# A change to a kernel

A Trainium2 kernel in Tile for eight cores. Each change is traced through the code before it is run; then its result is given, and at the end why.

## The inputs

From the reference program:

~~~python
D_MODEL = 1024
BATCH = 1
SEQ = 256
DEPTH = 1
DEC_BATCH = 1
DEC_SEQ = 512
PAST_LEN = 128
GRID_W = 64
MIX_WIDTH = D_MODEL
NA_HEADS = 8
NA_HEAD_DIM = 64
NA_WIDTH = NA_HEADS * NA_HEAD_DIM
NA_ROWS = 8
NA_COLS = 16
RET_HEADS = 4
RET_HEAD_DIM = 128
RET_WIDTH = RET_HEADS * RET_HEAD_DIM
RET_CHUNK = 128
ROPE_BASE = 10000.0
IN_COLS = 3 * NA_WIDTH + 4 * RET_WIDTH
PEER_HEADS = 8
PEER_QDIM = 256
PEER_HALF = PEER_QDIM // 2
N_KEYS = 128
N_EXPERTS = N_KEYS * N_KEYS
PEER_TOPK = 16
PEER_BLOCK = 128
EPS = 1e-6
kernel_name = 'hymba_na_retnet_peer_encoder'
_drawn_inputs = setup_float32
def setup_float32(seed: int = 0) -> dict:
    key = jax.random.key(0)
    ks = jax.random.split(key, 16)
    f32 = jnp.float32
    base = 1.0 - 2.0 ** (-5.0 - jnp.arange(RET_HEADS, dtype=f32))
    logit = jnp.log(base) - jnp.log1p(-base)
    return {
        'x_prompt': jax.random.normal(ks[0], (BATCH, SEQ, D_MODEL), f32),
        'x_sample': jax.random.normal(ks[1], (DEC_BATCH, DEC_SEQ, D_MODEL), f32),
        'norm1_g': 1.0 + 0.02 * jax.random.normal(ks[2], (DEPTH, D_MODEL), f32),
        'w_in': jax.random.normal(ks[3], (DEPTH, D_MODEL, IN_COLS), f32) * D_MODEL ** -0.5,
        'na_rpb': 0.1 * jax.random.normal(ks[4], (DEPTH, NA_HEADS, 2 * NA_ROWS - 1, 2 * NA_COLS - 1), f32),
        'ret_decay_fwd': logit[None, :] + 0.1 * jax.random.normal(ks[5], (DEPTH, RET_HEADS), f32),
        'ret_decay_bwd': logit[None, :] + 0.1 * jax.random.normal(ks[6], (DEPTH, RET_HEADS), f32),
        'ret_norm_g': 1.0 + 0.02 * jax.random.normal(ks[7], (DEPTH, RET_WIDTH), f32),
        'w_out': jax.random.normal(ks[8], (DEPTH, MIX_WIDTH, D_MODEL), f32) * MIX_WIDTH ** -0.5,
        'norm2_g': 1.0 + 0.02 * jax.random.normal(ks[9], (DEPTH, D_MODEL), f32),
        'peer_w_q': jax.random.normal(ks[10], (DEPTH, D_MODEL, PEER_HEADS * PEER_QDIM), f32) * D_MODEL ** -0.5,
        'peer_sub_keys': jax.random.normal(ks[11], (DEPTH, PEER_HEADS, 2, N_KEYS, PEER_HALF), f32) * PEER_HALF ** -0.5,
        'peer_u': jax.random.normal(ks[12], (DEPTH, N_EXPERTS, D_MODEL), f32) * D_MODEL ** -0.5,
        'peer_v': 0.5 * jax.random.normal(ks[13], (DEPTH, N_EXPERTS, D_MODEL), f32),
        'final_g': 1.0 + 0.02 * jax.random.normal(ks[14], (D_MODEL,), f32),
    }
def setup_float32(seed=0):
    import zlib
    import numpy as np
    out = dict(_drawn_inputs(seed))
    spreads = {}
    factors = {}
    for name, (base, spread) in spreads.items():
        noise = np.random.default_rng([zlib.crc32(name.encode()), seed]).standard_normal(out[name].shape)
        drawn = base * np.exp(spread * noise) if base else spread * noise
        out[name] = __import__('jax').numpy.asarray(drawn.astype(out[name].dtype))
    for name, factor in factors.items():
        out[name] = (out[name] * factor).astype(out[name].dtype)
    return out
def setup_inputs():
    return {k: jnp.asarray(v).astype(jnp.bfloat16) for k, v in setup_float32(0).items()}
~~~

## The kernel

This version passes the check below. Parts that the changes do not touch are left out, as marked.

~~~python
import math
import numpy as np
import concourse.bass as bass
from concourse import mybir
BF = mybir.dt.bfloat16
H = mybir.dt.float16
F32 = mybir.dt.float32
I16 = mybir.dt.int16
I32 = mybir.dt.int32
ACT = mybir.ActivationFunctionType
ALU = mybir.AluOpType
AX = mybir.AxisListType
GROUPS = [list(range(8))]
EPS = 1e-6
NEG = -30000.0
def input_shard_spec():
    chip = ("core_a", "core_b", "hbm")
    return {"peer_u": (None, chip, None), "peer_v": (None, chip, None)}
def _consts():
    inv = 1.0 / (10000.0 ** (np.arange(0, 128, 2, dtype=np.float64) / 128.0))
    pos = np.arange(512, dtype=np.float64)
    ang = np.concatenate([inv, inv])[:, None] * pos[None, :]
    cos = np.cos(ang)
    sin = np.sin(ang)
    sin[64:] *= -1.0
    rotq, diff = [], []
    p = np.arange(128)
    for par in range(2):
        qp = np.concatenate([32 * r + 16 * par + np.arange(16) for r in range(8)])
        qs = np.concatenate([64 * r + 32 * par + np.arange(32) for r in range(8)])
        idx = np.concatenate([qp, qs])
        rotq.append(np.concatenate([cos[:, idx], sin[:, idx]], axis=1))
        ms = np.arange(14) - 6
        ds = (64 * ms[:, None] + np.arange(32)[None, :] + 32 * par).reshape(-1)
        mp = np.arange(12) - 4
        dp = (32 * mp[:, None] + np.arange(16)[None, :] + 16 * par).reshape(-1)
        d = np.concatenate([ds, dp])[None, :] - p[:, None]
        diff.append(np.concatenate([np.maximum(d, 0), np.maximum(-d, 0)], axis=1))
    c = np.arange(64)
    cs = np.clip(c - 8, 0, 48)
    inside = (c[None, :] >= cs[:, None]) & (c[None, :] < cs[:, None] + 16)
    mask = np.where(inside, 0.0, NEG)
    mask = np.concatenate([mask, mask], axis=0)[::-1]
    main = np.concatenate(
        [np.eye(128), np.tile(np.arange(128.0)[None, :], (128, 1)), mask, np.eye(128)[::-1], cos, sin], axis=1
    )
    return (
        main.astype(np.float16),
        np.stack(rotq).astype(np.float16),
        np.stack(diff).astype(np.int16),
        np.tile(np.repeat(np.arange(128), 8).astype(np.float16)[None, :], (128, 1)),
    )
def kernel(tc, ins, outs):
    nc = tc.nc
    c_main, c_rotq, c_diff, c_iota8 = _consts()
    d_main = nc.inline_tensor(c_main, name="c_main")
    d_rotq = nc.inline_tensor(c_rotq, name="c_rotq")
    d_diff = nc.inline_tensor(c_diff, name="c_diff")
    d_iota8 = nc.inline_tensor(c_iota8, name="c_iota8")
    pid = nc.partition_id()
    head = pid // 2
    par = pid % 2
    xp, xs = ins["x_prompt"][0], ins["x_sample"][0]
    w_in = ins["w_in"][0].rearrange("(k p) c -> p k c", p=128)
    with (
        tc.sbuf_pool(name="keep", bufs=1) as keep,
        tc.psum_pool(name="psa", bufs=4) as psa,
        tc.psum_pool(name="psb", bufs=4) as psb,
    ):
        cm = keep.tile([128, 1472], H, name="cm")
        ident = cm[:, 0:128]
        flip = cm[:, 320:448]
        id32 = keep.tile([128, 128], F32, name="id32")
        iota32 = keep.tile([128, 128], I32, name="iota32")
        ut = keep.tile([128, 8, 2048], BF, name="ut", tag="ut")
        wq = keep.tile([128, 8, 2048], BF, name="wq", tag="wq")
        keysT = keep.tile([128, 2048], BF, name="keysT")
        fgb = keep.tile([96, 1024], BF, name="fgb")
        x2 = keep.tile([96, 1024], F32, name="x2")
        h2T = keep.tile([128, 8, 96], H, name="h2T")
        h2all = keep.tile([128, 8, 768], H, name="h2all", tag="h2all")
        cn = keep.tile([96, 1], F32, name="cn")
        mhalf = keep.tile([128, 8], F32, name="mhalf")
        nc.gpsimd.memset(mhalf[:], -0.5)
        def rsqrt(out, in_, n, scale):
            m = in_.shape[1]
            t = keep.tile([128, 8], F32, name="rs_t", tag="rs_t", bufs=4)
            nc.vector.tensor_scalar(t[0:n, 0:m], in_, scale, EPS, ALU.mult, ALU.add)
            nc.gpsimd.tensor_tensor(out, t[0:n, 0:m], mhalf[0:n, 0:m], ALU.pow)
        epst = keep.tile([128, 1], F32, name="epst")
        nc.gpsimd.memset(epst[:], EPS)
        def rsqrt_act(out, in_, p, scale):
            root = nc.scalar.activation(out, in_, ACT.Sqrt, scale=scale, bias=epst[p, :])
            nc.vector.reciprocal(out, out)
            return root
        def warm(rhs, lhsT, n):
            jp = psb.tile([128, 512], F32, name="jp", tag="b")
            for _ in range(n):
                nc.tensor.matmul(jp[0 : lhsT.shape[1], 0 : rhs.shape[1]], lhsT, rhs, start=True, stop=True)
        def after(ld, trig, why):
            tc.add_manual_dep(
                ld.ins,
                trig.ins.name,
                mybir.DependencyInfo(mybir.DependencyClass.Sync, mybir.DependencyReason.DATA),
                reason=why,
            )
        with tc.sbuf_pool(name="early", bufs=1) as ea:
            tab = ea.tile([128, 1], F32, name="tab")
            nc.scalar.activation(tab[:], epst[:], ACT.Sqrt)
            rp = ea.tile([16, 128], BF, name="rp")
            nc.vector.memset(rp[:], 0.0)
            nc.sync.dma_start(out=rp[1:16, 48:79], in_=ins["na_rpb"][0, bass.ds(pid, 1)].rearrange("a r c -> (a r) c"))
            xo = ea.tile([96, 1024], BF, name="xo")
            nc.scalar.dma_start(out=xo[32:96, :], in_=xs[bass.ds(pid * 64, 64), :])
            nc.sync.dma_start(out=xo[0:32, :], in_=xp[bass.ds(pid * 32, 32), :])
            g1b = ea.tile([96, 1024], BF, name="g1b")
            nc.sync.dma_start(out=g1b[:], in_=ins["norm1_g"][0:1, :].partition_broadcast(96))
            nc.sync.dma_start(out=cm[:, 0:448], in_=d_main[:, 0:448])
            dec = ea.tile([128, 2], BF, name="dec")
            nc.gpsimd.dma_start(out=dec[:, 0:1], in_=ins["ret_decay_fwd"][0:1, bass.ds(head, 1)].partition_broadcast(128))
            nc.gpsimd.dma_start(out=dec[:, 1:2], in_=ins["ret_decay_bwd"][0:1, bass.ds(head, 1)].partition_broadcast(128))
            ng = ea.tile([128, 1], BF, name="ng")
            nc.gpsimd.dma_start(out=ng[:], in_=ins["ret_norm_g"][0, bass.ds(head * 128, 128)].unsqueeze(1))
            d_rp = nc.dram_tensor("d_rp", [1, 16, 128], BF)
            nc.sync.dma_start(out=d_rp[0], in_=rp[:])
            w = ea.tile([128, 8, 704], BF, name="w")
            def load_na(s):
                return nc.sync.dma_start(out=w[:, :, 64 * s : 64 * s + 64], in_=w_in[:, :, bass.ds(512 * s + 64 * pid, 64)])
            def load_ret(j, s):
                return nc.sync.dma_start(
                    out=w[:, :, 192 + 128 * j : 320 + 128 * j],
                    in_=w_in[:, :, bass.ds(1536 + 512 * s + 128 * head, 128)],
                )
            load_na(0)
            load_na(1)
            load_ret(1, 1)
            t2 = ea.tile([128, 15, 64], BF, name="t2")
            rp_ap = d_rp[:, :, :]
            for half in range(2):
                nc.sync.dma_start(
                    out=t2[64 * half : 64 * half + 64, :, :],
                    in_=bass.AP(rp_ap.tensor, 128 * half, [[1, 64], [128, 15], [1, 64]]),
                )
            h1 = ea.tile([96, 1024], H, name="h1", tag="xh")
            h1T = ea.tile([128, 8, 96], H, name="h1T")
            hTs = [ea.tile([128, 8, 384], H, name=f"hT{hf}") for hf in range(2)]
            ssq = ea.tile([96, 2], F32, name="ssq")
            ssum = ea.tile([96, 1], F32, name="ssum")
            rstd = ea.tile([96, 1], F32, name="rstd")
            junk = ea.tile([96, 1024], BF, name="junk", tag="junk")
            xg = ea.tile([96, 1024], F32, name="xg", tag="pT512")
            nc.scalar.activation(junk[:, 0:512], xo[:, 0:512], ACT.Square, accum_out=ssq[:, 0:1])
            nc.vector.scalar_tensor_tensor(
                junk[:, 512:1024], xo[:, 512:1024], 1.0, xo[:, 512:1024], ALU.mult, ALU.mult, accum_out=ssq[:, 1:2]
            )
            nc.vector.tensor_tensor(ssum[:], ssq[:, 0:1], ssq[:, 1:2], ALU.add)
            rsqrt_act(rstd[:], ssum[:], slice(0, 96), 1.0 / 1024)
            for hf in range(2):
                hs = slice(hf * 512, (hf + 1) * 512)
                nc.vector.tensor_tensor(xg[:, hs], xo[:, hs], g1b[:, hs], ALU.mult)
            identb = ea.tile([96, 96], BF, name="identb")
            ones32 = ea.tile([96, 128], F32, name="ones32")
            onesb = ea.tile([128, 1], BF, name="onesb")
# ... lines 164 to 168 left out
            ptx = psb.tile([128, 8, 128], BF, name="ptx", tag="b")
            for k in range(8):
                nc.tensor.transpose(ptx[:, k, 0:96], xo[:, k * 128 : (k + 1) * 128], identb[:])
            for hf in range(2):
                pt = psb.tile([128, 8, 128], H, name="pt", tag="b")
                hs = slice(hf * 512, (hf + 1) * 512)
                nc.vector.tensor_scalar(h1[:, hs], xg[:, hs], rstd[:], None, ALU.mult)
                for k in range(4 * hf, 4 * hf + 4):
                    nc.tensor.transpose(pt[:, k, 0:96], h1[:, k * 128 : (k + 1) * 128], ident[0:96, 0:96])
                if hf == 0:
                    nc.scalar.copy(h1T[:, 0:4, :], pt[:, 0:4, 0:96])
                else:
                    h1_done = nc.vector.tensor_copy(h1T[:, 4:8, :], pt[:, 4:8, 0:96])
            xoT = ea.tile([128, 768], BF, name="xoT")
            s1 = ea.tile([96, 1], F32, name="s1")
            dg = ea.tile([96, 96], F32, name="dg")
            why = "behind the norm"
            after(nc.vector.tensor_copy(xoT[:].rearrange("p (k t) -> p k t", k=8), ptx[:, :, 0:96]), h1_done, why)
            after(nc.vector.tensor_scalar(s1[:], rstd[:], 1.0, None, ALU.min), h1_done, why)
            nc.vector.tensor_scalar(dg[:], id32[0:96, 0:96], s1[:], None, ALU.mult)
            warm(cm[:, 0:448], h1T[:, 3, :], 8)
            with tc.collective(replica_groups=GROUPS, shared_outs=[t[:] for t in hTs], sems=2) as cc:
                incs = [
# ... lines 192 to 199 left out
                for hf in range(2):
                    cc.wait_inc(cc.sems[hf], incs[hf], acquire=[hTs[hf][:]])
                trig0 = cc.last_trigger
            h4s = [t[:].rearrange("p r (k t) -> p r k t", k=4) for t in hTs]
            why = "loads behind the gather of the rows"
            after(nc.sync.dma_start(out=cm[:, 448:1472], in_=d_main[:, 448:1472]), h1_done, why)
            after(load_ret(2, 0), h1_done, why)
            rotq = ea.tile([128, 768], H, name="rotq")
            after(nc.sync.dma_start(out=rotq[:], in_=d_rotq[bass.ds(par, 1)].rearrange("a p c -> (a p) c")), h1_done, why)
            after(load_ret(3, 3), h1_done, why)
            diff = ea.tile([128, 1280], I16, name="diff")
            after(nc.sync.dma_start(out=diff[:], in_=d_diff[bass.ds(par, 1)].rearrange("a p c -> (a p) c")), h1_done, why)
            after(load_na(2), h1_done, why)
            after(load_ret(0, 2), h1_done, why)
            t2m = ea.tile([128, 15, 64], H, name="t2m")
            nc.vector.tensor_tensor(t2m[:], t2[:], cm[:, 256:320].unsqueeze(1).broadcast_to([128, 15, 64]), ALU.add)
            keys_rows = ins["peer_sub_keys"][0].rearrange("h s n c -> (h s n) c")
            after(nc.sync.dma_start_transpose(out=keysT[:].unsqueeze(1), in_=keys_rows), trig0, why)
            after(nc.sync.dma_start_transpose(out=ut[:, :, 0:256], in_=ins["peer_u"][0, 0:256, :]), trig0, why)
            wo = ea.tile([128, 8, 1024], BF, name="wo")
            wo_src = ins["w_out"][0].rearrange("(k p) d -> p k d", p=128)
            for k in range(2):
                after(nc.sync.dma_start(out=wo[:, 4 * k : 4 * k + 4, :], in_=wo_src[:, 4 * k : 4 * k + 4, :]), trig0, why)
            g2T = ea.tile([128, 8], BF, name="g2T")
            after(nc.sync.dma_start(out=g2T[:], in_=ins["norm2_g"][0].rearrange("(k p) -> p k", p=128)), trig0, why)
            wq_src = ins["peer_w_q"][0].rearrange("(k p) c -> p k c", p=128)
            def load_wq(c, trig):
                after(
                    nc.sync.dma_start(out=wq[:, :, c * 256 : (c + 1) * 256], in_=wq_src[:, :, c * 256 : (c + 1) * 256]),
                    trig,
                    "weights of the queries",
                )
            for c in range(3):
                load_wq(c, trig0)
            nd = ea.tile([128, 2], F32, name="nd")
            ab = ea.tile([128, 2], F32, name="ab")
            lg = ea.tile([128, 2], F32, name="lg")
            after(nc.vector.tensor_scalar(nd[:], dec[:], -1.0, None, ALU.mult), h1_done, "decays behind the norm")
            nc.vector.tensor_tensor(ab[:], nd[:], dec[:], ALU.max)
            nc.scalar.activation(ab[:], ab[:], ACT.Exp, scale=-1.0)
            nc.scalar.activation(ab[:], ab[:], ACT.Ln, bias=1.0)
            nc.scalar.activation(tab[:], ab[:, 0:1], ACT.Tanh)
            nc.vector.tensor_scalar(nd[:], dec[:], 0.0, None, ALU.min)
            nc.vector.tensor_tensor(lg[:], nd[:], ab[:], ALU.subtract)
            lsc = ea.tile([128, 1], F32, name="lsc")
            nc.vector.memset(lsc[:], -0.5 * math.log(128.0))
            ngh = ea.tile([128, 1], F32, name="ngh")
            after(nc.vector.tensor_scalar(ngh[:], ng[:], 0.5, None, ALU.mult), h1_done, "gain behind the norm")
            dmat = ea.tile([128, 640], H, name="dmat")
            dback = ea.tile([128, 640], H, name="dback")
            blocks = ((0, 256), (256, 512))
            def rows_of(k, t0):
                h = h4s[k // 4]
                return h[:, :, k % 4, 0:32] if t0 == 0 else h[:, :, k % 4, 32:96]
            hqp = ea.tile([128, 8, 8, 16], H, name="hqp")
            hqs = ea.tile([128, 8, 8, 32], H, name="hqs")
            hN = ea.tile([128, 8, 768], H, name="hN", tag="hN")
            for hf in range(2):
                ks = slice(4 * hf, 4 * hf + 4)
                h4 = h4s[hf]
                nc.vector.tensor_copy(hN[:, ks, 256:768].rearrange("p k (r t) -> p r k t", r=8), h4[:, :, :, 32:96])
                nc.gpsimd.tensor_copy(hN[:, ks, 0:256].rearrange("p k (r t) -> p r k t", r=8), h4[:, :, :, 0:32])
                nc.gpsimd.tensor_copy(hqp[:, ks], h4[:, :, :, bass.ds(par * 16, 16)].rearrange("p r k t -> p k r t"))
                nc.gpsimd.tensor_copy(hqs[:, ks], h4[:, :, :, bass.ds(par * 32 + 32, 32)].rearrange("p r k t -> p k r t"))
            send1 = ea.tile([128, 8, 144], H, name="send1")
            recv1 = ea.tile([128, 8, 144], H, name="recv1")
            nc.gpsimd.memset(send1[64:128, :, 0:96], 0.0)
            qT = ea.tile([64, 768], H, name="qT")
            kT = ea.tile([64, 768], H, name="kT")
            rkT = ea.tile([128, 768], H, name="rkT")
            rqT = ea.tile([128, 384], H, name="rqT")
            sg = ea.tile([128, 384], F32, name="sg")
            v = ea.tile([128, 6, 192], H, name="v")
            pTs = [ea.tile([128, tn // 128, tn], H, name="pT", tag=f"pT{tn}") for _, tn in blocks]
            sts = [ea.tile([128, 2, 128], H, name="st0"), ea.tile([128, 4, 256], H, name="st1")]
            mv = ea.tile([128, 3, 2], F32, name="mv")
            rr = ea.tile([128, 3], F32, name="rr")
            def bank():
                return psb.tile([128, 512], F32, name="psj", tag="b")
            def project(ps, c0, t0, tn, hf):
                for k in range(4 * hf, 4 * hf + 4):
                    mm = nc.tensor.matmul(ps[:, 0:tn], w[:, k, c0 : c0 + 128], rows_of(k, t0), start=k == 0, stop=k == 7)
                return mm
            def split_qk(ps, t0, tn):
                nc.scalar.mul(qT[:, t0 : t0 + tn], ps[0:64, 0:tn], 0.125)
                nc.vector.tensor_copy(kT[:, t0 : t0 + tn], ps[64:128, 0:tn])
            def rotate(out, ps, n, cos, sin):
                t0_ = ea.tile([128, 512], H, name="t0", tag="t0", bufs=2)
                t1 = ea.tile([128, 512], H, name="t1", tag="t1", bufs=2)
                t3 = ea.tile([128, 512], H, name="t3", tag="t3", bufs=2)
                nc.scalar.copy(t0_[:, 0:n], ps[:, 0:n])
                nc.vector.tensor_tensor(t3[0:64, 0:n], t0_[64:128, 0:n], sin[64:128], ALU.mult)
                nc.vector.tensor_tensor(t3[64:128, 0:n], t0_[0:64, 0:n], sin[0:64], ALU.mult)
                nc.vector.tensor_tensor(t1[:, 0:n], t0_[:, 0:n], cos, ALU.mult)
                return nc.vector.tensor_tensor(out, t1[:, 0:n], t3[:, 0:n], ALU.add)
            def rotate_rk(ps, t0, tn):
                rotate(rkT[:, t0 : t0 + tn], ps, tn, cm[:, 448 : 448 + tn], cm[:, 960 : 960 + tn])
            def project_q(ps, c0):
                for q, o, n in ((hqp, 0, 128), (hqs, 128, 256)):
                    for k in range(8):
                        nc.tensor.matmul(ps[:, o : o + n], w[:, k, c0 : c0 + 128], q[:, k, :, :], start=k == 0, stop=k == 7)
            def project_v(n):
                ps = bank()
                for k in range(8):
                    nc.tensor.matmul(ps[:, 0:192], hN[:, k, n * 128 : (n + 1) * 128], w[:, k, 128:320], start=k == 0, stop=k == 7)
                return nc.scalar.copy(v[:, n, :], ps[:, 0:192])
            def na_scores(t0, tn, a):
                rows = tn // 64
                s_ps = psa.tile([128, 512], F32, name="s_ps", tag="a")
                s0 = 7 - 2 * a
                bias = nc.tensor.matmul(s_ps[:, 0:tn], flip, t2m[:, s0 : s0 + rows, :].rearrange("p r c -> p (r c)"), start=True, stop=False)
                after(bias, half_done, "bias behind the first half")
                nc.tensor.matmul(s_ps[:, 0:tn], qT[:, t0 + a * 128 : t0 + (a + 1) * 128], kT[:, t0 : t0 + tn], start=False, stop=True)
                nm = ea.tile([128, 1], F32, name="nm", tag="nm", bufs=4)
                sm = ea.tile([128, 1], F32, name="sm", tag="sm", bufs=6)
                mx = nc.vector.tensor_reduce(nm[:], s_ps[:, 0:tn], AX.X, ALU.max, negate=True)
                pr = ea.tile([128, tn], H, name="pr", tag=f"pr{tn}", bufs=tn // 128)
                ex = nc.scalar.activation(pr[:, 0:tn], s_ps[:, 0:tn], ACT.Exp, bias=nm[:], accum_out=sm[:])
                return pr, sm, ex, mx
            def na_scale(tn, pr, sm, *_):
                nc.vector.reciprocal(sm[:], sm[:])
                return nc.vector.tensor_scalar(pr[:, 0:tn], pr[:, 0:tn], sm[:], None, ALU.mult)
            def na_probs(t0, tn, a, pr, sm, *_):
                nt = tn // 128
                pt = psb.tile([128, 8, 128], H, name="pt", tag="b")
                for kt in range(nt):
                    nc.tensor.transpose(pt[:, kt, :], pr[:, kt * 128 : (kt + 1) * 128], ident)
                (nc.vector.tensor_copy if t0 == 0 else nc.scalar.copy)(pTs[t0 // 256][:, 0:nt, a * 128 : (a + 1) * 128], pt[:, 0:nt, :])
            def na_out(t0, tn):
                nt = tn // 128
                o_ps = psa.tile([128, 512], F32, name="o_ps", tag="a")
                for kt in range(nt):
                    mm = nc.tensor.matmul(
                        o_ps[0:64, 0:tn], v[:, t0 // 128 + kt, 0:64], pTs[t0 // 256][:, kt, 0:tn], start=kt == 0, stop=kt == nt - 1
                    )
                c0 = 0 if t0 == 0 else 32
                nc.scalar.copy(send1[0:64, :, c0 : c0 + tn // 8], o_ps[0:64, 0:tn].rearrange("p (r i) -> p r i", r=8))
                return mm
            def ret_scores(t0, kt):
                q0, qn = (0, 128) if t0 == 0 else (128, 256)
                s_ps = psa.tile([128, 512], F32, name="s_ps", tag="a")
                nc.tensor.matmul(s_ps[:, 0:qn], rkT[:, t0 + kt * 128 : t0 + (kt + 1) * 128], rqT[:, q0 : q0 + qn], start=True, stop=True)
                off = 448 + 16 * (4 - 4 * kt) if t0 == 0 else 32 * (6 - 2 * kt)
                st = nc.vector.tensor_tensor(sts[t0 // 256][:, kt, 0:qn], s_ps[:, 0:qn], dmat[:, off : off + qn], ALU.mult)
                after(st, scaled, "decays behind the probabilities")
            def ret_out(t0):
                nk, nj, j0 = (2, 1, 0) if t0 == 0 else (4, 2, 1)
                st = sts[t0 // 256]
                o_ps = psa.tile([128, 512], F32, name="o_ps", tag="a")
# ... lines 349 to 357 left out
                for j in range(nj):
                    bs = ea.tile([128, 6], F32, name="bs", tag="bs", bufs=3)
# ... lines 360 to 362 left out
            def ret_norm(op, os_, rpt):
                rsqrt(rr[:], mv[:, :, 1], 128, 1.0)
                ocs = []
                for j, o in enumerate((op[:, 0:128], os_[:, 0:128], os_[:, 128:256])):
                    oc = ea.tile([128, 128], BF, name="oc", tag="oc", bufs=3)
                    nc.vector.tensor_scalar(oc[:], o, mv[:, j, 0:1], None, ALU.subtract)
                    ocs.append(oc)
                for j in range(3):
                    rd = ea.tile([128, 128], H, name="rd", tag="rd", bufs=3)
# ... lines 372 to 378 left out
            def ret_send(o, n, f0, f1, rpt):
                return nc.vector.scalar_tensor_tensor(
                    send1[:, :, f0:f1],
                    rpt[:, o : o + n].rearrange("p (r i) -> p r i", r=8),
                    ngh[:],
                    sg[:, o : o + n].rearrange("p (r i) -> p r i", r=8),
                    ALU.mult,
                    ALU.mult,
                )
# ... lines 388 to 399 left out
            rotate_rk(rkp, p0, pn)
            sp = [na_scores(s0_, sn, a) for a in range(2)]
            project(rks, 320, s0_, sn, 1)
            rotate_rk(rks, s0_, sn)
            sp += [na_scores(s0_, sn, a) for a in range(2, 4)]
            why = "decays behind the scores"
            after(nc.scalar.activation(dmat[:], diff[:, 0:640], ACT.Exp, bias=lsc[:], scale=lg[:, 0:1]), sp[1][2], why)
            after(nc.scalar.activation(dback[:], diff[:, 640:1280], ACT.Exp, scale=lg[:, 1:2]), sp[2][2], why)
            after(nc.vector.tensor_tensor(dmat[:], dmat[:], dback[:], ALU.mult), sp[3][3], why)
            ps = bank()
            project_q(ps, 448)
            rotate(rqT[:], ps, 384, rotq[:, 0:384], rotq[:, 384:768])
            for x in pp:
                na_scale(pn, *x)
            for x in sp:
                scaled = na_scale(sn, *x)
            ps = bank()
            project_q(ps, 576)
            nc.scalar.activation(sg[:], ps[:, 0:384], ACT.Tanh, scale=0.5)
            nc.vector.scalar_tensor_tensor(sg[:], sg[:], 1.0, ps[:, 0:384], ALU.add, ALU.mult)
            project_v(0)
            project_v(1)
# ... lines 422 to 427 left out
            with tc.collective(replica_groups=GROUPS, shared_outs=[recv1[:]], sems=1) as cc:
# ... lines 429 to 436 left out
                rpt = psb.tile([128, 512], F32, name="rpt", tag="b")
                on = ret_norm(op, os_, rpt)
                ret_send(0, 128, 96, 112, rpt)
                psx = psa.tile([128, 512], F32, name="psx", tag="a")
                nc.tensor.matmul(psx[:, 0:96], ones32[:], dg[:], start=True, stop=True)
                sent = ret_send(128, 256, 112, 144, rpt)
                big = ea.tile([128, 3072], F32, name="big", tag="hN")
# ... lines 444 to 462 left out
            mix = ea.tile([128, 8, 96], H, name="mix")
# ... lines 464 to 469 left out
            rs = ea.tile([96, 1], F32, name="rs")
            cd = ea.tile([96, 96], F32, name="cd")
            with tc.collective(replica_groups=GROUPS, shared_outs=[h2all[:]], sems=2) as cc:
                for d0, dn in ((0, 3), (3, 3), (6, 2)):
                    hs = slice(d0 * 96, (d0 + dn) * 96)
                    ps = psa.tile([128, 512], F32, name="ps", tag="a")
                    for j in range(dn):
                        d = d0 + j
                        for k in range(8):
                            mixed = nc.tensor.matmul(
                                ps[:, j * 96 : j * 96 + 96], wo[:, k, d * 128 : (d + 1) * 128], mix[:, k, :], start=k == 0, stop=k == 7
                            )
                    nc.vector.tensor_tensor(x2T[:, hs], ps[:, 0 : dn * 96], xoT[:, hs], ALU.add)
                    nc.vector.tensor_tensor(x2s[:, hs], x2T[:, hs], gs_[:, hs], ALU.mult)
                    nc.scalar.activation(sq[:, hs], x2T[:, hs], ACT.Square)
                def queries(ps, c, ks):
                    for k in ks:
                        mm = nc.tensor.matmul(
                            ps[:, c % 4, 0:96], wq[:, k, c * 128 : (c + 1) * 128], x2s[:, k * 96 : k * 96 + 96], start=k == 0, stop=k == 7
                        )
                        after(mm, mixed, "behind the output projection")
                    return mm
                psq = [psb.tile([128, 4, 128], F32, name="psq", tag="b") for _ in range(2)]
                for q in range(2):
                    queries(psq[q], 4 * q, range(6))
                pm = psa.tile([128, 512], F32, name="pm", tag="a")
                xts = []
                for hf in range(2):
                    xts.append(psb.tile([128, 512], F32, name="xt", tag="b"))
                    for j in range(4 - 2 * hf):
                        o = hf * 384 + j * 96
                        nc.tensor.transpose(xts[hf][0:96, j * 128 : j * 128 + 128], x2T[:, o : o + 96], id32[:])
                for k in range(8):
                    nc.tensor.matmul(pm[0:96, 0:1], sq[:, k * 96 : k * 96 + 96], onesb[:], start=k == 0, stop=k == 7)
                for j in range(2, 4):
                    o = 384 + j * 96
                    nc.tensor.transpose(xts[1][0:96, j * 128 : j * 128 + 128], x2T[:, o : o + 96], id32[:])
                nc.scalar.activation(rs[:], pm[0:96, 0:1], ACT.Sqrt, scale=1.0 / 1024, bias=epst[0:96, :])
                nc.vector.tensor_tensor(rs[:], rs[:], s1[:], ALU.mult)
                nc.vector.reciprocal(cn[:], rs[:])
                nc.vector.tensor_scalar(cd[:], id32[0:96, 0:96], cn[:], None, ALU.mult)
                pc = psa.tile([128, 512], F32, name="pc", tag="a")
                nc.tensor.matmul(pc[:, 0:96], ones32[:], cd[:], start=True, stop=True)
                for hf in range(2):
                    nc.scalar.copy(x2[:, hf * 512 : hf * 512 + 512], xts[hf][0:96, :])
                for hf in range(2):
                    nc.vector.tensor_tensor(
                        h2T[:, 4 * hf : 4 * hf + 4, :],
                        x2s[:, hf * 384 : hf * 384 + 384].rearrange("p (k t) -> p k t", k=4),
                        pc[:, 0:96].unsqueeze(1).broadcast_to([128, 4, 96]),
                        ALU.mult,
                    )
                cols = [slice(hf * 384, hf * 384 + 384) for hf in range(2)]
                incs = [
                    cc.remote_dma_broadcast_einops(
# ... lines 525 to 534 left out
        with tc.sbuf_pool(name="late", bufs=1, reuse_waits="tile") as la:
            vt = la.tile([128, 16, 1024], BF, name="vt")
# ... lines 537 to 544 left out
            iota8 = la.tile([128, 128, 8], H, name="iota8", tag="iota8")
# ... lines 546 to 549 left out
            qh = la.tile([128, 16, 96], H, name="qh", tag="qh")
            sc = la.tile([96, 16, 128], F32, name="sc", tag="sc")
            for q in range(2):
                queries(psq[q], 4 * q, range(6, 8))
            for q4 in range(4):
                ps = psq[q4] if q4 < 2 else psb.tile([128, 4, 128], F32, name="psq", tag="b")
# ... lines 556 to 559 left out
            for q4 in range(4):
                ps = psb.tile([128, 4, 128], F32, name="psq", tag="b")
# ... lines 562 to 573 left out
            act = la.tile([128, 2, 16, 384], BF, name="act")
            todo = [(b, i) for i in range(16) for b in range(2)]
            def first_product(n):
                ge = None
                for _ in range(min(n, len(todo))):
                    b, i = todo.pop(0)
                    ps = psa.tile([128, 512], F32, name="ps", tag="a")
# ... lines 581 to 594 left out
            top = la.tile([96, 16, 16], F32, name="top")
# ... lines 596 to 599 left out
            ti = la.tile([96, 8, 2, 16], I32, name="ti")
# ... lines 601 to 605 left out
            cand = la.tile([96, 8, 54], F32, name="cand")
            cidx = la.tile([96, 8, 54], I32, name="cidx")
# ... lines 608 to 624 left out
            mx = la.tile([96, 8], F32, name="mx")
# ... lines 626 to 630 left out
            best = la.tile([96, 8, 16], F32, name="best")
# ... lines 632 to 635 left out
            ent = la.tile([96, 3, 128], F32, name="ent", tag="ent")
            bi = la.tile([96, 2, 128], I32, name="bi")
# ... lines 638 to 642 left out
            den = la.tile([96, 8, 16], F32, name="den")
# ... lines 644 to 648 left out
            z = la.tile([96, 8], F32, name="z")
# ... lines 650 to 653 left out
            pe = psb.tile([128, 3, 128], F32, name="pe", tag="b")
            for j in range(3):
                nc.tensor.transpose(pe[:, j, 0:96], ent[:, j, :], id32[0:96, 0:96])
            entT = la.tile([128, 3, 96], H, name="entT")
            nc.vector.tensor_copy(entT[:], pe[:, :, 0:96])
            gs = keep.tile([128, 2, 8, 768], H, name="gs", tag="wq")
            gall = la.tile([128, 2, 8, 768], H, name="gall", tag="gall")
            for b in range(2):
                for t8 in range(6):
                    oh = la.tile([128, 2, 128, 8], H, name="oh", tag="oh", bufs=3)
# ... lines 664 to 669 left out
                    for half in range(2):
                        pg = psb.tile([128, 4, 128], F32, name="pg", tag="b")
# ... lines 672 to 686 left out
            osum = la.tile([48, 1024], BF, name="osum", tag="ent")
            x3g = la.tile([48, 1024], F32, name="x3g", tag="sc")
            sq3 = la.tile([48, 1024], BF, name="sq3", tag="qh")
            fin = la.tile([48, 1024], BF, name="fin", tag="iota8")
            fall = la.tile([48, 8, 1024], BF, name="fall", tag="gall")
            last = keep.tile([80, 3, 1024], F32, name="last", tag="h2all")
            osl = la.tile([80, 1024], BF, name="osl", tag="cidx")
            fall2 = keep.tile([80, 8, 1024], BF, name="fall2", tag="ut")
# ... lines 695 to 697 left out
            late = la.tile([128, 1], F32, name="late")
            nc.scalar.activation(late[:], act[:, 1, 15, 0:1], ACT.Sqrt, scale=0.0, bias=epst[:])
            def norm_half(g, p, hf, x2_, os_, x3g_, sq_, ssq_):
                hs = slice(hf * 512, (hf + 1) * 512)
                nc.vector.tensor_tensor(x2_[p, hs], x2_[p, hs], os_[p, hs], ALU.add)
                if g:
                    nc.scalar.activation(sq_[p, hs], x2_[p, hs], ACT.Square, accum_out=ssq_[p, hf : hf + 1])
                else:
                    nc.vector.scalar_tensor_tensor(
                        sq_[p, hs], x2_[p, hs], 1.0, x2_[p, hs], ALU.mult, ALU.mult, accum_out=ssq_[p, hf : hf + 1]
                    )
                nc.vector.tensor_tensor(x3g_[p, hs], x2_[p, hs], fgb[p, hs], ALU.mult)
            def norm_end(g, p, x3g_, fin_, ssq_):
                rstd3 = la.tile([96, 1], F32, name="rstd3", tag="rstd3", bufs=4)
                nc.vector.tensor_tensor(ssq_[p, 0:1], ssq_[p, 0:1], ssq_[p, 1:2], ALU.add)
                root = rsqrt_act(rstd3[p, :], ssq_[p, 0:1], p, 1.0 / 1024)
                c = 640 if g == 5 else 1024
                nc.vector.tensor_scalar(fin_[p, 0:c], x3g_[p, 0:c], rstd3[p, :], None, ALU.mult)
                if c < 1024:
                    nc.scalar.mul(fin_[p, c:1024], x3g_[p, c:1024], rstd3[p, :])
                return root
# ... lines 719 to 734 left out
            ssqs = [la.tile([96, 2], F32, name="ssq3", tag="ssq3", bufs=4) for _ in range(4)]
            pl = [slice(32 * g, 32 * g + 16) for g in range(3)]
            def second_product(t, hf, y):
                b, m = divmod(t, 3)
                hs = slice(hf * 512, (hf + 1) * 512)
                ps = psa.tile([128, 512], F32, name="ps", tag="a")
                for i in range(16):
                    nc.tensor.matmul(ps[:], act[:, b, i, m * 128 : (m + 1) * 128], vt[:, i, hs], start=i == 0, stop=i == 15)
                return nc.scalar.copy(y[:, hs], ps[:])
            def reduce_of(t, y, c0=0, c1=1024):
                dst = osum[16 * t : 16 * t + 16, :] if t < 3 else osl[pl[t - 3], c0:c1]
                return dst, y[:, c0:c1], True
            def single(t, hf):
                norm_half(t, pl[t - 3], hf, last[:, 0, :], osl, last[:, 1, :], sql, ssqs[t - 2])
            def single_end(t):
                return norm_end(t, pl[t - 3], last[:, 1, :], finl, ssqs[t - 2])
            def gather_of(t):
                return fall2[pl[t - 3]], finl[pl[t - 3]], False
            ys = [None] * 6
            for t in range(6):
                ys[t] = la.tile([128, 1024], BF, name="y", tag="oh", bufs=3)
# ... lines 756 to 795 left out
~~~

## The check

Each version is built for the chip and then run in the instruction-level simulator with its race detector on. The run must end, and the outputs must be finite and agree with the reference within bounds. A version can fail by a data race, a semaphore race, a deadlock, NaN or inf, wrong values, a read of memory that it has not written, or a refusal by the build. The simulator fills memory that was never written with NaN and refuses most reads of bytes that still belong to an earlier tile. Tile gives a tile its slot at its first write; tiles of one tag take their slots in the order in which the code first writes them, while other ready work may be reordered; a deadlock over slots is found when the kernel is built.

## Change 1, to the kernel above

~~~diff
--- before.py
+++ after.py
@@ -23,19 +23,14 @@
     cos = np.cos(ang)
     sin = np.sin(ang)
     sin[64:] *= -1.0
-    rotq, diff = [], []
+    diff = []
     p = np.arange(128)
     for par in range(2):
-        qp = np.concatenate([32 * r + 16 * par + np.arange(16) for r in range(8)])
-        qs = np.concatenate([64 * r + 32 * par + np.arange(32) for r in range(8)])
-        idx = np.concatenate([qp, qs])
-        rotq.append(np.concatenate([cos[:, idx], sin[:, idx]], axis=1))
         ms = np.arange(14) - 6
         ds = (64 * ms[:, None] + np.arange(32)[None, :] + 32 * par).reshape(-1)
         mp = np.arange(12) - 4
         dp = (32 * mp[:, None] + np.arange(16)[None, :] + 16 * par).reshape(-1)
-        d = np.concatenate([ds, dp])[None, :] - p[:, None]
-        diff.append(np.concatenate([np.maximum(d, 0), np.maximum(-d, 0)], axis=1))
+        diff.append(np.concatenate([ds, dp])[None, :] - p[:, None])
     c = np.arange(64)
     cs = np.clip(c - 8, 0, 48)
     inside = (c[None, :] >= cs[:, None]) & (c[None, :] < cs[:, None] + 16)
@@ -46,15 +41,13 @@
     )
     return (
         main.astype(np.float16),
-        np.stack(rotq).astype(np.float16),
         np.stack(diff).astype(np.int16),
         np.tile(np.repeat(np.arange(128), 8).astype(np.float16)[None, :], (128, 1)),
     )
 def kernel(tc, ins, outs):
     nc = tc.nc
-    c_main, c_rotq, c_diff, c_iota8 = _consts()
+    c_main, c_diff, c_iota8 = _consts()
     d_main = nc.inline_tensor(c_main, name="c_main")
-    d_rotq = nc.inline_tensor(c_rotq, name="c_rotq")
     d_diff = nc.inline_tensor(c_diff, name="c_diff")
     d_iota8 = nc.inline_tensor(c_iota8, name="c_iota8")
     pid = nc.partition_id()
@@ -109,12 +102,12 @@
             nc.scalar.activation(tab[:], epst[:], ACT.Sqrt)
             rp = ea.tile([16, 128], BF, name="rp")
             nc.vector.memset(rp[:], 0.0)
-            nc.sync.dma_start(out=rp[1:16, 48:79], in_=ins["na_rpb"][0, bass.ds(pid, 1)].rearrange("a r c -> (a r) c"))
             xo = ea.tile([96, 1024], BF, name="xo")
             nc.scalar.dma_start(out=xo[32:96, :], in_=xs[bass.ds(pid * 64, 64), :])
             nc.sync.dma_start(out=xo[0:32, :], in_=xp[bass.ds(pid * 32, 32), :])
             g1b = ea.tile([96, 1024], BF, name="g1b")
-            nc.sync.dma_start(out=g1b[:], in_=ins["norm1_g"][0:1, :].partition_broadcast(96))
+            nc.scalar.dma_start(out=g1b[:], in_=ins["norm1_g"][0:1, :].partition_broadcast(96))
+            nc.sync.dma_start(out=rp[1:16, 48:79], in_=ins["na_rpb"][0, bass.ds(pid, 1)].rearrange("a r c -> (a r) c"))
             nc.sync.dma_start(out=cm[:, 0:448], in_=d_main[:, 0:448])
             dec = ea.tile([128, 2], BF, name="dec")
             nc.gpsimd.dma_start(out=dec[:, 0:1], in_=ins["ret_decay_fwd"][0:1, bass.ds(head, 1)].partition_broadcast(128))
@@ -134,13 +127,11 @@
             load_na(0)
             load_na(1)
             load_ret(1, 1)
-            t2 = ea.tile([128, 15, 64], BF, name="t2")
+            g2r = ea.tile([8, 128], BF, name="g2r")
+            nc.sync.dma_start(out=g2r[:], in_=ins["norm2_g"][0].rearrange("(k p) -> k p", p=128))
+            t2 = ea.tile([64, 16, 64], BF, name="t2")
             rp_ap = d_rp[:, :, :]
-            for half in range(2):
-                nc.sync.dma_start(
-                    out=t2[64 * half : 64 * half + 64, :, :],
-                    in_=bass.AP(rp_ap.tensor, 128 * half, [[1, 64], [128, 15], [1, 64]]),
-                )
+            nc.sync.dma_start(out=t2[:], in_=bass.AP(rp_ap.tensor, 0, [[1, 64], [128, 16], [1, 64]]))
             h1 = ea.tile([96, 1024], H, name="h1", tag="xh")
             h1T = ea.tile([128, 8, 96], H, name="h1T")
             hTs = [ea.tile([128, 8, 384], H, name=f"hT{hf}") for hf in range(2)]
@@ -184,6 +175,10 @@
             dg = ea.tile([96, 96], F32, name="dg")
             why = "behind the norm"
             after(nc.vector.tensor_copy(xoT[:].rearrange("p (k t) -> p k t", k=8), ptx[:, :, 0:96]), h1_done, why)
+            g2T = ea.tile([128, 8], BF, name="g2T")
+            ptg = psa.tile([128, 1024], BF, name="ptg", tag="a")
+            nc.tensor.transpose(ptg[:, 0:8], g2r[:], identb[0:8, 0:8])
+            after(nc.vector.tensor_copy(g2T[:], ptg[:, 0:8]), h1_done, why)
             after(nc.vector.tensor_scalar(s1[:], rstd[:], 1.0, None, ALU.min), h1_done, why)
             nc.vector.tensor_scalar(dg[:], id32[0:96, 0:96], s1[:], None, ALU.mult)
             warm(cm[:, 0:448], h1T[:, 3, :], 8)
@@ -204,15 +199,19 @@
             why = "loads behind the gather of the rows"
             after(nc.sync.dma_start(out=cm[:, 448:1472], in_=d_main[:, 448:1472]), h1_done, why)
             after(load_ret(2, 0), h1_done, why)
-            rotq = ea.tile([128, 768], H, name="rotq")
-            after(nc.sync.dma_start(out=rotq[:], in_=d_rotq[bass.ds(par, 1)].rearrange("a p c -> (a p) c")), h1_done, why)
             after(load_ret(3, 3), h1_done, why)
-            diff = ea.tile([128, 1280], I16, name="diff")
+            diff = ea.tile([128, 640], I16, name="diff")
             after(nc.sync.dma_start(out=diff[:], in_=d_diff[bass.ds(par, 1)].rearrange("a p c -> (a p) c")), h1_done, why)
             after(load_na(2), h1_done, why)
             after(load_ret(0, 2), h1_done, why)
             t2m = ea.tile([128, 15, 64], H, name="t2m")
-            nc.vector.tensor_tensor(t2m[:], t2[:], cm[:, 256:320].unsqueeze(1).broadcast_to([128, 15, 64]), ALU.add)
+            for half in range(2):
+                nc.vector.tensor_tensor(
+                    t2m[64 * half : 64 * half + 64],
+                    t2[:, half : half + 15, :],
+                    cm[0:64, 256:320].unsqueeze(1).broadcast_to([64, 15, 64]),
+                    ALU.add,
+                )
             keys_rows = ins["peer_sub_keys"][0].rearrange("h s n c -> (h s n) c")
             after(nc.sync.dma_start_transpose(out=keysT[:].unsqueeze(1), in_=keys_rows), trig0, why)
             after(nc.sync.dma_start_transpose(out=ut[:, :, 0:256], in_=ins["peer_u"][0, 0:256, :]), trig0, why)
@@ -220,8 +219,6 @@
             wo_src = ins["w_out"][0].rearrange("(k p) d -> p k d", p=128)
             for k in range(2):
                 after(nc.sync.dma_start(out=wo[:, 4 * k : 4 * k + 4, :], in_=wo_src[:, 4 * k : 4 * k + 4, :]), trig0, why)
-            g2T = ea.tile([128, 8], BF, name="g2T")
-            after(nc.sync.dma_start(out=g2T[:], in_=ins["norm2_g"][0].rearrange("(k p) -> p k", p=128)), trig0, why)
             wq_src = ins["peer_w_q"][0].rearrange("(k p) c -> p k c", p=128)
             def load_wq(c, trig):
                 after(
@@ -241,12 +238,14 @@
             nc.scalar.activation(tab[:], ab[:, 0:1], ACT.Tanh)
             nc.vector.tensor_scalar(nd[:], dec[:], 0.0, None, ALU.min)
             nc.vector.tensor_tensor(lg[:], nd[:], ab[:], ALU.subtract)
+            lgn = ea.tile([128, 1], F32, name="lgn")
+            nc.vector.tensor_scalar(lgn[:], lg[:, 1:2], -1.0, None, ALU.mult)
             lsc = ea.tile([128, 1], F32, name="lsc")
             nc.vector.memset(lsc[:], -0.5 * math.log(128.0))
             ngh = ea.tile([128, 1], F32, name="ngh")
             after(nc.vector.tensor_scalar(ngh[:], ng[:], 0.5, None, ALU.mult), h1_done, "gain behind the norm")
             dmat = ea.tile([128, 640], H, name="dmat")
-            dback = ea.tile([128, 640], H, name="dback")
+            dl = ea.tile([128, 640], F32, name="dl")
             blocks = ((0, 256), (256, 512))
             def rows_of(k, t0):
                 h = h4s[k // 4]
@@ -283,17 +282,19 @@
             def split_qk(ps, t0, tn):
                 nc.scalar.mul(qT[:, t0 : t0 + tn], ps[0:64, 0:tn], 0.125)
                 nc.vector.tensor_copy(kT[:, t0 : t0 + tn], ps[64:128, 0:tn])
-            def rotate(out, ps, n, cos, sin):
+            def rotate(out, ps, n, pieces):
                 t0_ = ea.tile([128, 512], H, name="t0", tag="t0", bufs=2)
                 t1 = ea.tile([128, 512], H, name="t1", tag="t1", bufs=2)
                 t3 = ea.tile([128, 512], H, name="t3", tag="t3", bufs=2)
                 nc.scalar.copy(t0_[:, 0:n], ps[:, 0:n])
-                nc.vector.tensor_tensor(t3[0:64, 0:n], t0_[64:128, 0:n], sin[64:128], ALU.mult)
-                nc.vector.tensor_tensor(t3[64:128, 0:n], t0_[0:64, 0:n], sin[0:64], ALU.mult)
-                nc.vector.tensor_tensor(t1[:, 0:n], t0_[:, 0:n], cos, ALU.mult)
+                for cs, split, cos, sin in pieces:
+                    a, b, c = split(t0_[:, cs]), split(t1[:, cs]), split(t3[:, cs])
+                    nc.vector.tensor_tensor(c[0:64], a[64:128], sin[64:128], ALU.mult)
+                    nc.vector.tensor_tensor(c[64:128], a[0:64], sin[0:64], ALU.mult)
+                    nc.vector.tensor_tensor(b, a, cos, ALU.mult)
                 return nc.vector.tensor_tensor(out, t1[:, 0:n], t3[:, 0:n], ALU.add)
             def rotate_rk(ps, t0, tn):
-                rotate(rkT[:, t0 : t0 + tn], ps, tn, cm[:, 448 : 448 + tn], cm[:, 960 : 960 + tn])
+                rotate(rkT[:, t0 : t0 + tn], ps, tn, ((slice(0, tn), lambda x: x, cm[:, 448 : 448 + tn], cm[:, 960 : 960 + tn]),))
             def project_q(ps, c0):
                 for q, o, n in ((hqp, 0, 128), (hqs, 128, 256)):
                     for k in range(8):
@@ -403,12 +404,18 @@
             rotate_rk(rks, s0_, sn)
             sp += [na_scores(s0_, sn, a) for a in range(2, 4)]
             why = "decays behind the scores"
-            after(nc.scalar.activation(dmat[:], diff[:, 0:640], ACT.Exp, bias=lsc[:], scale=lg[:, 0:1]), sp[1][2], why)
-            after(nc.scalar.activation(dback[:], diff[:, 640:1280], ACT.Exp, scale=lg[:, 1:2]), sp[2][2], why)
-            after(nc.vector.tensor_tensor(dmat[:], dmat[:], dback[:], ALU.mult), sp[3][3], why)
+            after(nc.scalar.mul(dl[:], diff[:], lg[:, 0:1]), sp[1][2], why)
+            after(nc.vector.scalar_tensor_tensor(dl[:], diff[:], lgn[:], dl[:], ALU.mult, ALU.min), sp[2][3], why)
+            after(nc.scalar.activation(dmat[:], dl[:], ACT.Exp, bias=lsc[:]), sp[3][2], why)
             ps = bank()
             project_q(ps, 448)
-            rotate(rqT[:], ps, 384, rotq[:, 0:384], rotq[:, 384:768])
+            pieces = []
+            for o, n in ((0, 16), (128, 32)):
+                cs_, sn_ = (
+                    cm[:, c : c + 16 * n].rearrange("p (r t) -> p r t", r=8)[:, :, bass.ds(par * n, n)] for c in (448, 960)
+                )
+                pieces.append((slice(o, o + 8 * n), lambda x: x.rearrange("p (r t) -> p r t", r=8), cs_, sn_))
+            rotate(rqT[:], ps, 384, pieces)
             for x in pp:
                 na_scale(pn, *x)
             for x in sp:
@@ -491,27 +498,34 @@
                     return mm
                 psq = [psb.tile([128, 4, 128], F32, name="psq", tag="b") for _ in range(2)]
                 for q in range(2):
-                    queries(psq[q], 4 * q, range(6))
+                    firstq = queries(psq[q], 4 * q, range(6))
                 pm = psa.tile([128, 512], F32, name="pm", tag="a")
+                def mean_square(ks):
+                    for k in ks:
+                        mm = nc.tensor.matmul(pm[0:96, 0:1], sq[:, k * 96 : k * 96 + 96], onesb[:], start=k == 0, stop=k == 7)
+                    return mm
+                def rows_back(hf):
+                    xts.append(psb.tile([128, 512], F32, name="xt", tag="b"))
+                    for j in range(4):
+                        o = hf * 384 + j * 96
+                        mm = nc.tensor.transpose(xts[hf][0:96, j * 128 : j * 128 + 128], x2T[:, o : o + 96], id32[:])
+                        after(mm, firstq, why)
+                    return mm
                 xts = []
-                for hf in range(2):
-                    xts.append(psb.tile([128, 512], F32, name="xt", tag="b"))
-                    for j in range(4 - 2 * hf):
-                        o = hf * 384 + j * 96
-                        nc.tensor.transpose(xts[hf][0:96, j * 128 : j * 128 + 128], x2T[:, o : o + 96], id32[:])
-                for k in range(8):
-                    nc.tensor.matmul(pm[0:96, 0:1], sq[:, k * 96 : k * 96 + 96], onesb[:], start=k == 0, stop=k == 7)
-                for j in range(2, 4):
-                    o = 384 + j * 96
-                    nc.tensor.transpose(xts[1][0:96, j * 128 : j * 128 + 128], x2T[:, o : o + 96], id32[:])
-                nc.scalar.activation(rs[:], pm[0:96, 0:1], ACT.Sqrt, scale=1.0 / 1024, bias=epst[0:96, :])
+                why = "behind the norm"
+                mean_square(range(6))
+                mm = rows_back(0)
+                after(mean_square(range(6, 7)), mm, why)
+                summed = mean_square(range(7, 8))
+                after(rows_back(1), summed, why)
+                root = nc.scalar.activation(rs[:], pm[0:96, 0:1], ACT.Sqrt, scale=1.0 / 1024, bias=epst[0:96, :])
                 nc.vector.tensor_tensor(rs[:], rs[:], s1[:], ALU.mult)
                 nc.vector.reciprocal(cn[:], rs[:])
                 nc.vector.tensor_scalar(cd[:], id32[0:96, 0:96], cn[:], None, ALU.mult)
                 pc = psa.tile([128, 512], F32, name="pc", tag="a")
                 nc.tensor.matmul(pc[:, 0:96], ones32[:], cd[:], start=True, stop=True)
                 for hf in range(2):
-                    nc.scalar.copy(x2[:, hf * 512 : hf * 512 + 512], xts[hf][0:96, :])
+                    after(nc.scalar.copy(x2[:, hf * 512 : hf * 512 + 512], xts[hf][0:96, :]), root, why)
                 for hf in range(2):
                     nc.vector.tensor_tensor(
                         h2T[:, 4 * hf : 4 * hf + 4, :],
~~~

### Trace

1. The hunks, in order.
- `_consts`: the rotq table goes; `diff` keeps the signed distance.
- Constants: `c_rotq` and `d_rotq` go, and three values are returned and unpacked.
- The `rp` load moves below `xo`; the `g1b` load moves to the scalar queue.
- `g2r` [8,128] is loaded; `t2` becomes [64,16,64] with one DMA.
- `ptg` (psa, tag "a") takes a transpose of `g2r`; `g2T` is copied from it.
- `rotq` goes; `diff` is [128,640]; `t2m` is made by two adds.
- The old `g2T` load goes.
- `lgn` is new; `dl` F32 replaces `dback`.
- `rotate` takes `pieces`; `rotate_rk` passes one piece.
- `dmat` comes from mul, min and Exp; `rotate(rqT)` reads `cm` at a runtime offset.
- Output projection: sums in `pm` and transposes to `xts` are reordered; the `x2` copies wait on `root`.

2. Constants. The distances are 14·32 + 12·16 = 448 + 192 = 640 columns per parity, so the stack is [2,128,640], matching `diff`. Their extremes are 64·7 + 31 + 32 = 511 and -384 - 127 = -511, which fit int16. Return order and unpacking both read main, diff, iota8. No printed line still names `c_rotq`, `d_rotq`, `rotq` or `dback`.

3. Does the moved `rp` load still precede its reader? `memset(rp)` comes first, then the load into rows 1 to 15, then `dma_start(out=d_rp[0], in_=rp[:])` further down. Program order among the three is intact, so the tracked dependencies are the same. `g1b` is still loaded in full before the product with `xo`.

4. Does the single `t2` DMA stay inside `d_rp`? The largest index is 63 + 15·128 + 63 = 2046, below 2048. Old half 0 held rows 0..14 and half 1 held rows 1..15, on offset 128. The new slices `t2[:, half : half + 15, :]` give 0..14 and 1..15 of 16. The bytes agree.

5. Is the mask the same for the upper half? It is two copies of 64 rows, reversed: row p holds mask[(127-p) mod 64]. Row 64+q gives mask[63-q], and row q gives mask[63-q] as well. Thus `cm[0:64, 256:320]` serves both. Both inputs start at partition 0 in each add; only the output starts at 64. The Trainium skill's VectorE page restricts two SBUF inputs in different quadrants, and here they share one. All 128 partitions of `t2m` are written before `na_scores` reads them.

6. `g2T`. `g2r[k,p]` holds norm2_g[128k+p], and its transpose gives [p,k], the old layout. `ptg` is 1024·2 = 2048 bytes, one bank. The output is bf16 like the input, with 8 unit-step elements from the bank's start. The Trainium skill's PSUM page says a 2-byte transpose writes pairs as words, with each element in place if the run is even and aligned; 8 is even. `identb[0:8,0:8]` is the corner of the identity that the `xo` transposes already use above. Its writing lines are left out, but sit before both uses.

7. Could `ptg` block tag "a"? It is the first printed psa tile of four slots. The transpose needs `g2r`, whose DMA needs no earlier result, and the copy needs `h1_done`, which depends on neither. The slot is freed after the copy. There is no ring of waits.

8. Decay values. Write f = lg[:,0], b = lg[:,1], both negative as log-sigmoids, and lgn = -b. For d = 100: `dl` = 100f, negative; the other is -100b, positive; min is 100f, the old forward exponent. For d = -100: the first is -100f, positive; the second is 100b, the old backward exponent. For d = 0 both are 0. Exp adds `lsc` once, as before. The sign of lgn is right, and `lg` is complete before `lgn` reads it.

9. Operands of that block. `nc.scalar.mul(dl, diff, lg[:,0:1])` reads int16 with a per-partition scale, as the old activation did. The vector op takes int16 and fp32 from quadrant 0; VectorE converts to fp32 internally and 511 is exact. It rewrites `dl` in place, same element for same element, and is a two-input op without a 2-port mode, so the half-split overlap hazard does not arise. The three instructions chain through `dl` under Tile's dependencies.

10. The waits of that block. `na_scores` returns (pr, sm, ex, mx). The triggers are sp[1][2] Exp, sp[2][3] max, sp[3][2] Exp, all earlier in the code and none depending on `dl` or `dmat`. `dmat`'s readers in `ret_scores` come behind `scaled`. No cycle forms.

11. The rotation of q. First piece: n = 16, `cm[:, 448:704]` as 8 × 32, runtime slice par·16 of 16, giving position 32r + 16·par + i. Second: n = 32, `cm[:, 448:960]` as 8 × 64, giving 64r + 32·par + i. Those are the removed qp and qs. Sine columns are 960:1216 and 960:1472, the last column of `cm`. The generator runs at once, so n is current; the lambda fixes only r = 8.

12. Shapes: slice(0,128) becomes [128,8,16] and slice(128,384) becomes [128,8,32], matching the tables. Together they fill 0..383 of t1 and t3, all that the final add reads. Each pair of inputs starts on the same quadrant (64 with 64, 0 with 0). For `rotate_rk` the identity lambda reproduces the old three products.

13. Is the runtime offset legal on VectorE? The printed vector instructions had none; gpsimd copies use `bass.ds(par * 16, 16)` in the same form. The largest start is 32 of 64, inside the row, and even elements keep 2-byte alignment. Slicing partitions of an access pattern that carries a runtime offset is new here. Nothing printed contradicts it; some builder risk remains. The `cm[:, 448:1472]` load is a tracked write that `rotate_rk` already waits for.

14. `pm` and `xts`. The sum starts at k = 0 and stops at k = 7, with k = 0..5, 6, 7 in order on one tile. Between them only transposes to `xts[0]`, another bank, run; so no start flag clears pm's bits. The PSUM page confines clearing to the output's bank and quadrants.

15. Slots: tag "b" holds psq0, psq1, xt0, xt1 = 4, as before. Tag "a" uses ps three times, then pm and pc, freed by the same readers. `xts` and `why` are bound before `rows_back` is called.

16. New edges: firstq → transposes; rows_back(0) → sum 6 → sum 7 → last transpose of rows_back(1); root → copies of `x2`. root needs pm, which needs sq and xts[0]'s transposes, but not the copies. psq0, psq1, xt0 and xt1 fit the four slots of tag "b", so no transpose needs a copy. Both halves write all four 128-column blocks, so `x2` gets 1024 columns. The chain is acyclic.

17. Space: `rotq` -1536, `diff` -1280, `dback` to `dl` +1280, `t2` +128, `g2r` +256, `lgn` a few bytes. The total shrinks.

18. Weighing. Values, layouts, slots and edges all close. The riskiest new access is the VectorE read of `cm` at a par-dependent offset, closed in value by the index equality of step 11 and in form by the gpsimd copies. The forecast is that this version passes.

Verdict before the run: it passes the check (chance of passing: 82 in 100).

### Result

The version passed the check.

## Why change 1 passed

A near version produced NaN or inf:

~~~text
concourse.bass_interp.WorkerFailure: Worker process crashed during simulation: 1 (exit code 1), 2 (exit code 1)
Worker 1 raised bass_rust.NonfiniteError: dmat_260 has 1328 nonfinite elements, 1.6210937500000002%
(The other workers' errors are in this exception's `raised`, and on stderr.)
~~~

From that version to this one:

~~~diff
--- before.py
+++ after.py
@@ -246,5 +246,5 @@
             after(nc.vector.tensor_scalar(ngh[:], ng[:], 0.5, None, ALU.mult), h1_done, "gain behind the norm")
             dmat = ea.tile([128, 640], H, name="dmat")
-            dback = ea.tile([128, 640], H, name="dback")
+            dl = ea.tile([128, 640], F32, name="dl")
             blocks = ((0, 256), (256, 512))
             def rows_of(k, t0):
@@ -405,7 +405,7 @@
             sp += [na_scores(s0_, sn, a) for a in range(2, 4)]
             why = "decays behind the scores"
-            after(nc.scalar.activation(dmat[:], diff[:], ACT.Exp, bias=lsc[:], scale=lg[:, 0:1]), sp[1][2], why)
-            after(nc.scalar.activation(dback[:], diff[:], ACT.Exp, bias=lsc[:], scale=lgn[:]), sp[2][2], why)
-            after(nc.vector.tensor_tensor(dmat[:], dmat[:], dback[:], ALU.min), sp[3][3], why)
+            after(nc.scalar.mul(dl[:], diff[:], lg[:, 0:1]), sp[1][2], why)
+            after(nc.vector.scalar_tensor_tensor(dl[:], diff[:], lgn[:], dl[:], ALU.mult, ALU.min), sp[2][3], why)
+            after(nc.scalar.activation(dmat[:], dl[:], ACT.Exp, bias=lsc[:]), sp[3][2], why)
             ps = bank()
             project_q(ps, 448)
~~~

The easiest place to break was the decay table. `diff` now holds signed distances from -511 to 511, so one of the two products is positive for every nonzero distance. The code takes the smaller exponent first: `nc.scalar.mul(dl[:], diff[:], lg[:, 0:1])`, then `ALU.mult, ALU.min` with `lgn`. Only then does it run `ACT.Exp, bias=lsc[:]` into fp16 `dmat`. Both `lg` columns are negative, so the minimum is at most 0 and no result exceeds exp(-0.5 ln 128), about 0.088. The positive products exist only in `dl`, which is F32, or inside the vector instruction, which computes in fp32.

The near version applied Exp to each signed product straight into fp16, and took the minimum afterwards. At the nominal head 0 decay, ln(1 - 1/32) is about -0.0317. Distance -511 gives 16.2 - 2.43 = 13.8, while fp16 ends near ln 65504 = 11.09. The message agrees: `dmat_260 has 1328 nonfinite elements`, and 1328 of 128·640 = 81920 is 1.621%. The message names the tile and not the instruction, but `dmat` has two writers there: the first Exp, and a minimum in which at most one operand has overflowed. The non-finite elements therefore come from the first Exp.

The checker stops on that intermediate. A minimum against inf would arithmetically still pick the finite operand; what a chip would then output was not run. The rule comes from the code's dtypes and the message.

The trace in hindsight. Step 8 decided it: it traced both signs of the distance, took the minimum on the exponents, and noted that Exp adds `lsc` once. It did not ask how large the positive product gets or whether fp16 could hold its exponential, which is what the order protects against.



Step 6 rested on left-out lines for the contents of `identb`. Step 13 left builder risk on the `par`-dependent slice of `cm` for VectorE; the pass settles that the build and simulator accept it and that its values agree within bounds. The order of sums and transposes in steps 14 to 16 also built and ran. The chip was not run.

To carry over. When a clamped pair of distances becomes one signed distance, check the magnitude of the discarded branch before Exp against the dtype of the tile it is written to. Here the minimum must not be taken on fp16 exponentials; this version takes it on the fp32 exponents.
